# Two transformer layers: mixed attention, gated recurrence and seven-product feed-forward

A Trainium2 kernel in Tile, and a series of changes to it. Each change is traced through the code, then its result is given.

The kernel keeps the activations that feed its projections channel-major, splits their fp32 operands into two fp32r parts and forms each of those products with three matmuls (`mm3`). Attention runs as a list of generator units, four differential heads first and then four neighbourhood pairs, stepped in a software pipeline; `in_turn` chains the instructions given to it under one key in trace order. The feed-forward up-projection, `ffn_up`, walks a list `seq` of seven block products per `j`, plus `cg` and `cv` with context, with weight quarters made a few steps ahead by `make` and `quarters`, and results gathered from PSUM banks by `finish`. Tiles of one tag share a fixed number of slots, and the framework draws all data waits from the accesses it traces. Spills between phases go through DRAM tiles such as `att_s`, `g_s` and `x_s`.

## The inputs

The reference program's inputs, by name, type and shape:

~~~text
x: float32 [1, 1024, 1024]
c: float32 [1, 1024]
ctx: float32 [1, 256, 1024]
c_ctx: float32 [1024]
ada_w: float32 [2, 1024, 6144]
ada_b: float32 [2, 6144]
ln1_g: float32 [2, 1024]
ln1_b: float32 [2, 1024]
ln2_g: float32 [2, 1024]
ln2_b: float32 [2, 1024]
ffn_w_up: float32 [2, 1024, 5632]
ffn_conv_w: float32 [2, 3, 5632]
ffn_conv_b: float32 [2, 5632]
ffn_w_down: float32 [2, 2816, 1024]
att_w_in: float32 [1, 1024, 3072]
att_w_out: float32 [1, 1024, 1024]
diff_lq1: float32 [1, 64]
diff_lk1: float32 [1, 64]
diff_lq2: float32 [1, 64]
diff_lk2: float32 [1, 64]
diff_subln_g: float32 [1, 128]
na_rpb: float32 [1, 8, 15, 31]
rnn_w_in: float32 [1, 1024, 2048]
rnn_conv_w: float32 [1, 4, 1024]
rnn_conv_b: float32 [1, 1024]
rg_a_param: float32 [1, 2, 1024]
rg_wa: float32 [1, 2, 8, 128, 128]
rg_ba: float32 [1, 2, 8, 128]
rg_wx: float32 [1, 2, 8, 128, 128]
rg_bx: float32 [1, 2, 8, 128]
rnn_w_out: float32 [1, 1024, 1024]
~~~

## The kernel

This version passes the check below. Parts that the changes do not touch are left out, as marked.

~~~python
import itertools
from functools import partial
from contextlib import ExitStack
import numpy as np
import concourse.bass as bass
import concourse.tile as tile
from concourse import mybir
F32 = mybir.dt.float32
F32R = mybir.dt.float32r
AF = mybir.ActivationFunctionType
ALU = mybir.AluOpType
AX = mybir.AxisListType
PSUM = bass.MemoryType.PSUM
DRAM = bass.MemoryType.DRAM
P = 128
D = 1024
KD = D // P
TL = 1024
TC = 256
T = TL + TC
NT = T // P
NTL = TL // P
GW = 64
DFF = 2816
KF = DFF // P
ALPHA = float(np.float32((2 * 2) ** 0.25))
EPS = 1e-5
LAM0 = 0.8 - 0.6
NEG = -1e30
CHUNKS = ((0, 512), (512, 512), (1024, 256))
LCHUNKS = CHUNKS[:2]
KEEP = 2
KEEP_LAST = 3
FINISH = "PPPPMMDD"
C_LN = 0
C_FC = C_LN + 64
C_RC = C_FC + 352
C_RG = C_RC + 40
C_END = C_RG + 48
class Kernel:
    def __init__(self, nc, tc, es, a):
# ... lines 42 to 49 left out
        d = es.enter_context(tc.tile_pool(name="dram", bufs=1, space=DRAM))
        self.qk_s = [d.tile([P, T], F32, name=f"qk_s{i}", tag=f"qk_s{i}") for i in range(16)]
        self.v_s = d.tile([NT, P, D], F32, name="v_s", tag="v_s")
        self.att_s = d.tile([KD, P, T], F32, name="att_s", tag="att_s")
        self.g_s = d.tile([KF, P, T], F32, name="g_s", tag="g_s")
        self.x_s = [d.tile([NT, P, D], F32, name=f"x_s{i}", tag=f"x_s{i}") for i in range(3)]
        self.gate_s = d.tile([2, 2, KD, 2, P], F32, name="gate_s", tag="gate_s")
        self.r_s = d.tile([KD, P, TL], F32, name="r_s", tag="r_s")
    def pool(self, es, name, bufs, space=bass.MemoryType.SB, **kw):
        return es.enter_context(self.tc.tile_pool(name=name, bufs=bufs, space=space,
                                                  reuse_waits="tile", **kw))
    def ld(self, out, in_):
        i = self.nc.sync.dma_start(out=out, in_=in_)
        if self.ld_key:
            self.in_turn(self.ld_key, i)
    def st(self, out, in_):
        return self.nc.sync.dma_start(out=out, in_=in_)
    def in_turn(self, key, first, last=None):
        if key in self.turns:
            self.after(first, self.turns[key])
        self.turns[key] = last or first
    def after(self, ins, prev):
        self.tc.add_manual_dep(ins.ins, prev.ins.name, mybir.DependencyInfo(
            mybir.DependencyClass.NoSync, mybir.DependencyReason.DATA), reason="order")
    def split(self, raw, h, l, sub=None):
        self.cast = self.nc.scalar.copy(h, raw)
        (sub or self.nc.vector).tensor_sub(l, raw, h.bitcast(F32))
    def load_split(self, pool, src, shape, tag, rbufs, bufs, sub=None, cast=None):
        raw = pool.tile(shape, F32, name=tag + "r", tag=tag + "r", bufs=rbufs)
        h = pool.tile(shape, F32R, name=tag + "h", tag=tag + "q", bufs=bufs)
        l = pool.tile(shape, F32R, name=tag + "l", tag=tag + "q", bufs=bufs)
# ... lines 81 to 87 left out
    def weight(self, src, shape=(P, KD, P), sub=None, cast=None):
        return self.load_split(self.ring, src, list(shape), "w", 3, 6, sub or self.nc.gpsimd, cast)
    def mm3(self, out, a, b, first=True, last=True, **kw):
        mm = self.nc.tensor.matmul
        i = mm(out, a[0], b[0], start=first, stop=False, **kw)
        mm(out, a[0], b[1], start=False, stop=False, **kw)
        j = mm(out, a[1], b[0], start=False, stop=last, **kw)
        if self.pe_key:
            self.in_turn(self.pe_key, i, j)
    def bcast_row(self, tile_, row):
        self.ld(tile_, row.to_broadcast([P, row.shape[-1]]))
    def setup(self):
        nc, c, a = self.nc, self.const, self.a
        craw = c.tile([P, KD, 2], F32, name="craw")
        self.ld(craw, a["cc"])
        cs = c.tile([P, KD, 2], F32, name="cs")
        nc.scalar.activation(cs, craw, AF.Silu)
        self.s4 = c.tile([P, KD, 4], F32R, name="s4")
        nc.scalar.copy(self.s4[:, :, 0:2], cs)
        nc.vector.tensor_sub(self.s4[:, :, 2:4], cs, self.s4[:, :, 0:2].bitcast(F32))
        self.sel = c.tile([5, 2], F32, name="sel")
        self.ld(self.sel, a["sel"])
        self.ident = c.tile([P, P], F32, name="ident")
        self.cv = c.tile([P, C_END], F32, name="cv")
        self.mhalf = c.tile([P, 1], F32, name="mhalf")
        nc.gpsimd.memset(self.mhalf, -0.5)
        self.modc = [c.tile([P, 6, KD, 2], F32, name=f"modc{l}") for l in range(2)]
        self.modA = [c.tile([P, KD, 2], F32, name=f"modA{i}") for i in range(3)]
        self.modB = [c.tile([P, KD, 2], F32, name=f"modB{i}") for i in range(3)]
    def setup2(self, tmp):
# ... lines 118 to 120 left out
        lq = tmp.tile([P, 4, 64], F32, name="lq")
        self.ld(lq, a["lqk"].unsqueeze(0).to_broadcast([P, 4, 64]))
        self.gv = c.tile([P, 1], F32, name="gv")
        self.ld(self.gv, a["subln"])
        nc.vector.tensor_scalar_mul(self.gv, self.gv, 1.0 - LAM0)
        lp = tmp.tile([P, 2, 64], F32, name="lp")
        ls = c.tile([P, 2], F32, name="ls")
        self.nlam = c.tile([P, 1], F32, name="nlam")
# ... lines 129 to 133 left out
    def lnv(self, l, which):
        return self.cv[:, C_LN + (l * 4 + which) * 8:C_LN + (l * 4 + which) * 8 + 8]
    def fold(self, i, l_ln, ln, l_mod, sh, sc, n=2):
# ... lines 137 to 140 left out
        A, B = self.modA[i][:, :, :n], self.modB[i][:, :, :n]
# ... lines 142 to 144 left out
    def ada(self, pool, jobs, b):
        nc = self.nc
        nr = max(2 if l == 0 or part < 2 else 1 for l, part in jobs)
        rows = pool.tile([P, nr, D], F32, name="c_rows")
        self.ld(rows, self.a["c_rows"][:nr].unsqueeze(0).to_broadcast([P, nr, D]))
        nc.scalar.activation(rows, rows, AF.Silu)
        bias = pool.tile([P, 2, 6, KD], F32, name="ada_b")
        self.ld(bias, self.a["ada_b"])
        for l, part in jobs:
            n = 2 if l == 0 or part < 2 else 1
            assert n <= nr
            sums = pool.tile([P, KD, 2], F32, name="sums", tag="sums", bufs=2)
            for k in range(KD):
                w = self.ring.tile([P, D], F32, name="wr", tag="wr")
                self.ld(w, self.a["ada_w"][l, part, k])
                for s in range(n):
                    out = w if s == n - 1 else self.banks(b, w=D)
                    nc.vector.scalar_tensor_tensor(out, w, 1.0, rows[:, s], op0=ALU.mult, op1=ALU.mult,
                                                   accum_out=sums[:, k, s:s + 1])
                if k < KD - 1:
                    yield
            nc.vector.scalar_tensor_tensor(
                self.modc[l][:, part, :, :n], sums[:, :, :n], 1.0 if part in (1, 4) else 0.0,
                bias[:, l, part].unsqueeze(2).to_broadcast([P, KD, n]), op0=ALU.add, op1=ALU.add)
            if part in (2, 5):
                row = (pool.tile([KD, 2, P], F32, name="row", tag="row") if n == 2 else
                       self.ln.tile([P, 512], F32, name="m", tag="m", bufs=2)[:KD, :2 * P].rearrange(
                           "k (s c) -> k s c", s=2))
                ps = self.bank()[:KD, :n * P]
                for s in range(n):
                    nc.tensor.transpose(ps[:, s * P:(s + 1) * P], self.modc[l][:, part, :, s], self.ident)
                nc.scalar.copy(row[:, :n], ps.rearrange("k (s c) -> k s c", s=n))
                self.st(self.gate_s[l, part // 3, :, :n], row[:, :n])
            yield
    def rows_to_channels(self, pool, ps, bias, dsts):
        nc = self.nc
        rows = pool.tile([5, 512], F32, name="ada_rows", tag="ada_rows", bufs=2)
# ... lines 182 to 196 left out
    def alloc_h(self, es, **kw):
        pool = self.pool(es, "h", 1, **kw)
        self.hh = pool.tile([P, KD, T], F32R, name="hh")
        self.hl = pool.tile([P, KD, T], F32R, name="hl")
    def alloc_q(self, es, ctx):
        pool = self.pool(es, "hq", 1, side="right")
        two = lambda name, w=(KD // 2, 512): tuple(pool.tile([P, *w], F32R, name=name + i) for i in "hl")
# ... lines 204 to 207 left out
        self.m12 = [p12.tile([P, 512], F32, name=f"m12{k}", tag=f"m12{k}") for k in range(KD // 2)]
    def modulate_q(self, ys, t0, fold):
# ... lines 210 to 212 left out
        A, B = self.modA[fold], self.modB[fold]
        for k in range(KD):
# ... lines 215 to 218 left out
            m = (self.m12[k][:, c0:c0 + n] if raw else
                 self.ln.tile([P, 512], F32, name="m", tag="m", bufs=2)[:, :n])
# ... lines 221 to 227 left out
    def sums(self, es):
        nc, K = self.nc, range(KD // 2)
        f = lambda ap: ap.bitcast(F32)
        part = lambda n, k: tuple(f(i[:, k]) for i in self.q[n])
        es_t = ExitStack()
        pool = self.pool(es, "hq1", 1)
        tiles = {(n, k): pool.tile([P, 2, 512], F32R, name=n, tag=f"{n}{k}")
                 for n in ("t1", "t2", "t3", "t4") for k in K if n != "t4" or k < 2}
        pool_t = self.pool(es_t, "tq", 1)
        tmp = lambda: pool_t.tile([P, 512], F32, name="tq", tag="tq", bufs=2)
        def parts(n, k, t, sub):
            o = tiles[n, k]
            self.split(t, o[:, 0], o[:, 1], sub)
        def t2(k):
            t, (h, l) = tmp(), part("b11", k)
            nc.vector.tensor_add(t, self.m12[k], h)
            nc.vector.tensor_add(t, t, l)
            parts("t2", k, t, nc.vector)
            return t
        def t4(k, t):
            h, l = part("b21", k)
            nc.vector.tensor_sub(t, h, t)
            nc.vector.tensor_add(t, t, l)
            parts("t4", k, t, nc.gpsimd if k % 2 else nc.vector)
        for k in K:
            t, (h, l) = tmp(), part("b11", k)
            nc.vector.tensor_sub(t, self.m12[k], h)
            nc.vector.tensor_sub(t, t, l)
            parts("t1", k, t, nc.vector)
            t, (h, l) = self.m12[k], part("b22", k)
            nc.gpsimd.tensor_sub(t, h, t)
            nc.gpsimd.tensor_add(t, t, l)
        ts = [t2(0), t2(1)]
        for k in K:
            parts("t3", k, self.m12[k], nc.gpsimd)
        t4(0, ts[0])
        ts.append(t2(2))
        t4(1, ts[1])
        ts.append(t2(3))
        self.es12.close()
        pool = self.pool(es, "hq2", 1, side="right")
        for k in (2, 3):
            tiles["t4", k] = pool.tile([P, 2, 512], F32R, name="t4", tag=f"t4{k}")
            t4(k, ts[k])
        es_t.close()
        for n in ("t1", "t2", "t3", "t4"):
            self.q[n] = tuple([tiles[n, k][:, i] for k in K] for i in range(2))
    def block(self, out, w, c0, cn, more=()):
        more = iter(more)
        for k in range(KD):
            self.mm3(out, (w[0][:, k], w[1][:, k]),
                     (self.hh[:, k, c0:c0 + cn], self.hl[:, k, c0:c0 + cn]), k == 0, k == KD - 1)
            next(more, None)
    def qkv(self, esa):
        nc, a = self.nc, self.a
        with ExitStack() as es:
# ... lines 284 to 286 left out
            with ExitStack() as es1:
                vp = self.pool(es1, "vproj", 1)
                wv = []
                def w_v(half, k):
                    raw = self.ring.tile([P, 512], F32, name="wvr", tag="wr")
                    h = vp.tile([P, 512], F32R, name="wvh", tag=f"wvh{k}")
                    lo = vp.tile([P, 512], F32R, name="wvl", tag=f"wvl{k}")
                    self.ld(raw, a["w_v"][half, k])
                    self.split(raw, h, lo, nc.gpsimd)
                    wv.append((h, lo))
                def v_part(half, t, ps, ks):
# ... lines 298 to 301 left out
                    if k == KD - 1:
                        v = vp.tile([P, 512], F32, name="v", tag="v", bufs=2)
# ... lines 304 to 306 left out
                for q in range(4):
                    rows = self.banks(7)
                    for c in range(4):
                        raw = self.sets[0].tile([P, 2, 512], F32, name="ada_raw",
                                                tag=("kh0", "kh1", "kl0", "kl1", "v")[(4 * q + c) % 5])
                        w = [self.ring.tile([P, 2, 512], F32R, name="w" + i, tag="wq", bufs=6)
# ... lines 313 to 331 left out
                    for k in (2 * q, 2 * q + 1):
                        xr = self.sets[0].tile([P, T], F32, name="x_raw",
# ... lines 334 to 358 left out
            with ExitStack() as es1:
                qp = self.pool(es1, "qkproj", 1)
                more = self.ada(qp, [(0, p) for p in (2, 3, 4, 5)] + [(1, 0), (1, 1)], 0)
                cos = qp.tile([P, TL], F32, name="cos")
                sin = qp.tile([P, TL], F32, name="sin")
# ... lines 364 to 368 left out
                for n, i in enumerate((0, 4, 1, 5, 2, 6, 3, 7, 8, 12, 9, 13, 10, 14, 11, 15)):
# ... lines 370 to 379 left out
                    q = qp.tile([P, T], F32, name="q", tag="q")
# ... lines 381 to 387 left out
                    if i < 8:
                        rot = qp.tile([P, TL], F32, name="rot", tag="rot")
# ... lines 390 to 398 left out
    def heads(self, n, out, sub=None):
# ... lines 400 to 403 left out
        v = pool.tile([P, NT, P], F32, name="v", tag="v")
        out.append((parts, v))
        for m in range(2):
            rows = slice(m * 64, m * 64 + 64)
            qr = pool.tile([P, T], F32, name="qr", tag="qr")
            kr = pool.tile([P, T], F32, name="kr", tag="kr")
# ... lines 410 to 412 left out
            qs = pool.tile([P, T], F32R, name="qs", tag=f"qs{m}")
            kh = pool.tile([P, T], F32R, name="kh", tag=f"kh{m}")
            kl = pool.tile([P, T], F32R, name="kl", tag=f"kl{m}")
# ... lines 416 to 425 left out
        self.ld(v, self.v_s[:, :, n * P:(n + 1) * P].rearrange("t p e -> p t e"))
    def dve(self, ins):
        self.in_turn("att_dve", ins)
    def pl(self, ins):
        self.in_turn("att_pool", ins)
    def act(self, *args, **kw):
        self.in_turn("att_act", self.nc.scalar.activation(*args, **kw))
    def mm(self, *args, **kw):
        self.in_turn("att_pe", self.nc.tensor.matmul(*args, **kw))
    def turn(self, out, in_):
        self.in_turn("att_pe", self.nc.tensor.transpose(out, in_, self.ident))
    def room(self):
        self.rooms = self.rooms % 4 + 1
        i = self.rooms - 1
        return (self.pool_p if i < 2 else self.pool_a).tile([P, T], F32, name="p", tag=f"p{i % 2}")
    def scores(self, out, parts, tq, k0, n):
        qs, kh, kl = parts
        q = qs[:, tq:tq + P]
        self.mm(out, q, kh[:, k0:k0 + n], start=True, stop=False)
        self.mm(out, q, kl[:, k0:k0 + n], start=False, stop=True)
    def attention(self):
        with ExitStack() as es:
            self.pool_a = self.pool(es, "att", 1)
            d = self.diff
            n = NatAttention(self, d.heads)
            units = [(d, h, b) for h in range(4) for b in range(NTL + 1)]
            nd = len(units)
            units += [(n, h, j, m) for h in range(4) for j in range(NTL + 1) for m in range(2)
                      if j < NTL or m == 0]
            steps = [self.first] + [o.unit(*u) for o, *u in units[1:]]
            due = n.before = []
            def s(i, n=1):
                if 0 <= i < len(units):
                    for _ in range(n):
                        next(steps[i], None)
            def done(i):
                if 0 <= i < nd and units[i][2] == NTL:
                    due.append((i + (3 if i < nd - 1 else 6), units[i][0].finish(units[i][1])))
            def f(i, n=1):
                if due and due[0][0] <= i:
                    for _ in range(n):
                        if next(due[0][1], 0) == 0:
                            due.pop(0)
                            break
            for i in range(nd):
# ... lines 471 to 488 left out
            for i in range(nd, len(units) + 2):
# ... lines 490 to 494 left out
                if t >= nd:
                    s(t, 2)
                    f(i, 2)
                if i < len(units):
                    n.ahead(*units[i][1:])
                if i == nd:
                    s(nd - 1, 2)
                    done(nd - 1)
                elif t > nd:
                    s(t - 1, 2)
            n.finish()
    def turn_out(self, o, blk, scale, bank):
        st = self.pool_a.tile([P, T], F32, name="st", tag="st", bufs=1)
        for g0 in range(0, NT, 4):
            gn = min(4, NT - g0)
            ot = self.banks(next(bank), w=gn * P)
            for i in range(gn):
                self.turn(ot[:, i * P:(i + 1) * P], o[:, g0 + i])
            yield
            self.act(st[:, g0 * P:(g0 + gn) * P], ot, AF.Copy, scale=scale)
            if g0 + 4 >= NT:
                self.st(self.att_s[blk], st)
            yield
    def gates(self, pool, l, which, n):
        out = []
        for s in range(n):
            g = pool.tile([P, D], F32, name=f"g{s}")
# ... lines 522 to 525 left out
    def ln_vecs(self, pool, l, which):
        out = []
        for i in range(2):
            t_ = pool.tile([P, D], F32, name=f"lnv{i}")
            self.bcast_row(t_, self.a["lnv"][l * 4 + which * 2 + i:l * 4 + which * 2 + i + 1])
            out.append(t_)
        return out
    def ln_tile(self, pool, y, x, last):
        nc = self.nc
        s4 = pool.tile([P, 4], F32, name="s4", tag="s4", bufs=4)
# ... lines 536 to 545 left out
    def modulate(self, ys, t0, fold):
# ... lines 547 to 549 left out
        A, B = self.modA[fold], self.modB[fold]
        sl = slice(t0 * P, t0 * P + n)
        for k in range(KD):
# ... lines 553 to 555 left out
            m = self.ln.tile([P, 512], F32, name="m", tag="m", bufs=2)
# ... lines 557 to 561 left out
    def spare(self, which):
        which = itertools.cycle(which)
        self.bank = lambda: self.banks(next(which))
    def banks(self, i, n=1, w=None):
        return self.pb[:, i * 512:i * 512 + (w or n * 512)]
    def proj_ln(self, src, w, nk, l, which, nt, x_in, x_out, nx, fold, sizes, more=(), held={},
# ... lines 568 to 570 left out
        with ExitStack() as es:
# ... lines 572 to 577 left out
            for size in sizes:
# ... lines 579 to 587 left out
                for k in range(nk):
# ... lines 589 to 601 left out
                    else:
                        hl = (self.sets[0].tile([P, T], F32R, name="a", tag=("qs0", "kh0", "kl0")[k % 3])
                              if first else
                              self.aring.tile([P, T], F32R, name="a", tag=f"a{next(self.aslot)}"))
# ... lines 606 to 608 left out
                    else:
                        ar = (self.sets[0].tile([P, 512], F32, name="ar", tag=("qr", "kr", "v")[k % 3])
                              if first else
                              self.aring.tile([P, 512], F32, name="ar", tag="ar", bufs=3))
# ... lines 613 to 641 left out
                def norm(t):
                    x = pool.tile([P, D], F32, name="x", tag="x", bufs=3)
                    self.ld(x, x_in[t])
                    sums[t] = self.ln_tile(pool, ys[t], x, last(t))
                def rows(t):
                    nonlocal gb
                    gb = gb or self.ln_vecs(pool, l, which)
                    y = ys[t]
                    if last(t):
                        halves = [slice(i * 512, i * 512 + 512) for i in range(2)]
                        nm, rs = sums[t]
                        for hs in halves:
                            nc.vector.scalar_tensor_tensor(y[:, hs], y[:, hs], nm, gb[0][:, hs],
                                                           op0=ALU.add, op1=ALU.mult)
                        if FINISH[t] == "M":
                            for hs in halves:
                                nc.scalar.mul(y[:, hs], y[:, hs], rs)
                                nc.gpsimd.tensor_add(y[:, hs], y[:, hs], gb[1][:, hs])
                            self.st(x_out[t], y)
                            return
                        for hs in halves:
                            nc.vector.scalar_tensor_tensor(y[:, hs], y[:, hs], rs, gb[1][:, hs],
                                                           op0=ALU.mult, op1=ALU.add)
                            self.st(x_out[t][:, hs], y[:, hs])
                        return
                    xn = pool.tile([P, D], F32, name="xn", tag="xn", bufs=2)
                    (nc.vector if quarters and not units else nc.gpsimd).tensor_mul(xn, y, gb[0])
                    nc.gpsimd.tensor_add(xn, xn, gb[1])
                    self.st(x_out[t], xn)
                for (t, half), o in zip(group, acc):
                    hs = slice(half * 512, half * 512 + 512)
                    if half == 0:
                        ys[t] = self.ln.tile([P, T], F32, name="y", tag=f"y{t % 5}")[:, :D]
                    nc.vector.tensor_mul(ys[t][:, hs], o, gt[t >= NTL][:, hs])
                    if half == 1 and not units:
                        norm(t)
                if units:
                    for t in full:
                        norm(t)
                if not quarters:
                    for t in late:
                        rows(t)
# ... lines 684 to 702 left out
            def rest():
                for f in late:
                    f()
                es_rows.close()
# ... lines 707 to 710 left out
    def chain(self, left):
        while left:
            for _ in left[0]:
                yield
            left.pop(0)
    def conv(self, c, u, cvw):
        nc, n = self.nc, u.shape[-1]
        nc.scalar.activation(c, u, AF.Identity, scale=cvw[:, 1:2], bias=cvw[:, 3:4])
        nc.vector.scalar_tensor_tensor(c[:, 1:], u[:, :n - 1], cvw[:, 0:1], c[:, 1:],
                                       op0=ALU.mult, op1=ALU.add)
        nc.vector.scalar_tensor_tensor(c[:, :n - 1], u[:, 1:], cvw[:, 2:3], c[:, :n - 1],
                                       op0=ALU.mult, op1=ALU.add)
    def quarters(self, j, l, order):
        nc, half = self.nc, KD // 2
        have = {}
        def load(part):
            r = self.ring.tile([P, KD, P], F32, name="wr", tag="wr")
            self.ld(r, self.a["w_up"][l, part * KF + j])
            have[f"a{part + 1}1"], have[f"a{part + 1}2"] = r[:, :half], r[:, half:]
        load(0)
        if j > 1:
            load(1)
        yield
        def parts(x, sub):
            i = next(self.wslot)
            w = (self.ring.tile([P, 2, half, P], F32R, name="wq", tag="wq", bufs=6) if i < 6 else
                 self.aring.tile([P, T], F32R, name="aq", tag=f"a{i - 6}")[:, :D].rearrange(
                     "p (i k c) -> p i k c", i=2, k=half))
            self.split(x, w[:, 0], w[:, 1], sub)
            return w
        def tmp():
            return self.aring.tile([P, 512], F32, name="sq", tag="ar", bufs=3).rearrange(
                "p (k c) -> p k c", k=half)
        pl, dve = nc.gpsimd, nc.vector
        made = {"s1": ("a21", "a22", pl.tensor_add), "s2": ("s1", "a11", pl.tensor_sub),
                "s3": ("a11", "a21", pl.tensor_sub), "s4": ("a12", "s2", pl.tensor_sub)}
        def get(n):
            if n not in have and n[0] == "a":
                load(1)
            if n not in have:
                x, y, op = made[n]
                x, y = get(x), get(y)
                have[n] = tmp()
                op(have[n], x, y)
            return have[n]
        for n in order:
            yield n, parts(get(n), dve if n[0] == "a" else pl)
    SEVEN = {"p1": ("a11", "b11"), "p2": ("a12", "b21"), "p6": ("s2", "t2"), "p5": ("s1", "t1"),
             "p7": ("s3", "t3"), "p3": ("s4", "b22"), "p4": ("a22", "t4")}
    AHEAD = 4
    def ffn_up(self, l, nt, left, rows, lanes, jobs=()):
# ... lines 762 to 769 left out
        seq += [(j, i) for j in range(2)
                for i in (["p5", "p6", "p7", "p4"] if j in soon else ["p6", "p5", "p7", "p3", "p4"]) + cv]
        seq += [(j, i) for j in range(2, KF)
                for i in ["p1", "p2"] + cg + ["p6", "p5", "p7", "p3", "p4"] + cv]
        end = "cv" if ctx else "p4"
        wants = lambda i: {"cg": ("a11", "a12"), "cv": ("a21", "a22")}.get(i) or self.SEVEN[i][:1]
        with ExitStack() as es:
            self.spare((6, 7))
            more = iter(())
            making, made = {}, {}
            u, c, small = {}, {}, {}
            def make(j, names):
                if j not in making:
                    order = [w for jj, i in seq if jj == j for w in wants(i)]
                    if j in soon:
                        order[order.index("s4"):order.index("s4")] = ["s1", "s2"]
                        if not ctx and j == 0:
                            order = ["a11", "a12", "s1", "s2", "s3", "s4", "a22"]
                    making[j], made[j] = self.quarters(j, l, list(dict.fromkeys(order))), {}
                    next(making[j])
                while not all(i in made[j] for i in names):
                    k, w = next(making[j])
                    made[j][k] = w
                if j == 0 and not ctx and "s4" in names:
                    for k, w in making[j]:
                        made[j][k] = w
            def lane(i):
                return self.ln.tile([P, T], F32, name="lane", tag=f"y{lanes[i]}")
            def copy(ps):
                t_ = self.ln.tile([P, 512], F32, name="m", tag="m", bufs=2)
                nc.scalar.copy(t_, ps)
                return t_
            def chan(j, part):
                at = C_FC + (l * 44 + part * KF + j) * 4
                return self.cv[:, at:at + 4]
            def gate(j):
                if not ctx or j < 2:
                    c[j, 0] = lane(3)
                if ctx and j < 2:
                    self.conv(c[j, 0][:, TL:], self.banks(6 + j % 2)[:, :TC], chan(j, 0))
                self.conv(c[j, 0][:, :TL], u[j, 0][:, :TL], chan(j, 0))
                nc.scalar.activation(c[j, 0][:, :n], c[j, 0][:, :n], AF.Gelu_apprx_tanh)
            def finish(j, i):
                A, B, C = (self.banks(3 * (j % 2) + b) for b in range(3))
                X = self.banks(6 + j % 2)
                if i == "p1":
                    small[j, 1] = copy(A)
                elif i == "p2":
                    u[j, 0] = lane(j % 2)
                    nc.vector.tensor_add(u[j, 0][:, :512], B, small.pop((j, 1)))
                elif i == "cg":
                    if j > 1:
                        c[j, 0] = lane(3)
                        self.conv(c[j, 0][:, TL:], X[:, :TC], chan(j, 0))
                elif i == "p6":
                    small[j, 2] = copy(A)
                    if j in soon:
                        t_ = small.pop((j, 2))
                        nc.vector.tensor_add(t_, B, t_)
                        nc.vector.tensor_add(u[j, 0][:, 512:TL], C, t_)
                        gate(j)
                elif i == "p5":
                    small[j, 5] = copy(B if j in soon else C)
                elif i == "p7":
                    u[j, 1] = lane(2)
                    nc.vector.tensor_add(u[j, 1][:, 512:TL], A, small.pop((j, 5)))
                elif i == "p3":
                    if j not in soon:
                        nc.vector.tensor_add(u[j, 0][:, 512:TL], C, small.pop((j, 2)))
                        gate(j)
                elif i == "p4":
                    nc.scalar.copy(u[j, 1][:, :512], A)
                    c[j, 1] = lane(4)
                    self.conv(c[j, 1][:, :TL], u[j, 1][:, :TL], chan(j, 1))
                elif i == "cv":
                    self.conv(c[j, 1][:, TL:], X[:, TC:], chan(j, 1))
                if i == end:
                    g = u.pop((j, 0))
                    nc.vector.tensor_mul(g[:, :n], c.pop((j, 0))[:, :n], c.pop((j, 1))[:, :n])
                    u.pop((j, 1))
                    self.st(self.g_s[j, :, :n], g[:, :n])
                    del made[j], making[j]
            for at, (j, i) in enumerate(seq):
                for jj, ii in seq[at:at + self.AHEAD]:
                    make(jj, wants(ii))
                A, B, C = (self.banks(3 * (j % 2) + b) for b in range(3))
                X = self.banks(6 + j % 2)
                w = made[j]
                self.pe_key = "up" if at < 4 else None
                if at == 4:
                    for _ in left:
                        pass
                    rows()
                if at == 4 + len(soon):
                    self.sums(es)
                    if jobs:
                        more = self.ada(self.pool(es, "up", 1), jobs, 6)
                if i in ("cg", "cv"):
                    o = X[:, :TC] if i == "cg" else X[:, TC:]
                    for k in range(KD):
                        p = w[("a11", "a12") [k // half] if i == "cg" else ("a21", "a22")[k // half]]
                        self.mm3(o, (p[:, 0, k % half], p[:, 1, k % half]),
                                 (self.hc[0][:, k], self.hc[1][:, k]), k == 0, k == KD - 1)
                else:
                    o = {"p1": A, "p6": A, "p7": A, "p4": A, "p2": B, "p5": C, "p3": C}[i]
                    if j in soon and i == "p5":
                        o = B
                    wn, hn = self.SEVEN[i]
                    p, h = w[wn], self.q[hn]
                    begins = i in ("p1", "p2", "p5") or j in soon and i == "p3"
                    for k in range(half):
                        hk = [x[:, k] if hn[0] == "b" else x[k] for x in h]
                        self.mm3(o, (p[:, 0, k], p[:, 1, k]), hk,
                                 k == 0 and begins, k == half - 1, skip_group_check=True)
                        if at < 4 and at + k:
                            next(left, None)
                finish(j, i)
                if at >= 24 and i not in ("cg", "cv"):
                    next(more, None)
            for _ in more:
                pass
    def rnn(self, left):
# ... lines 892 to 896 left out
        t16 = lambda n: pool.tile([P, 16], F32, name=n)
# ... lines 898 to 914 left out
        big = lambda tag, bufs=1, w=T, dt=F32: pool.tile([P, w], dt, name=tag, tag=tag, bufs=bufs)
        px, py, pg = self.banks(0, w=T), self.banks(3, w=TL), self.banks(5, w=T)
        act = nc.scalar.activation
        def turn(*args, **kw):
            self.in_turn("rnn", act(*args, **kw))
        def lane(i, n):
            j = {0: 0, 1: 1, 4: 2}.get(i)
            if j is not None and n % 2:
                return self.aring.tile([P, T], F32, name="lane", tag=f"a{j}")
            return self.ln.tile([P, T], F32, name="lane", tag=f"y{i}")
        def dve(ins):
            self.in_turn("rnn_dve", ins)
        def gelu(n):
            yg = lane(4, n)[:, :TL]
            turn(yg, py, AF.Gelu_apprx_tanh)
            return yg
        def gates(n, g, xs, x, yg):
# ... lines 932 to 977 left out
            self.st(self.r_s[n], yg)
        def between(more, half, end):
            for k in range(KD):
                if k == KD // 2 - 1 and half or k == KD - 1 and end:
                    next(more)
                yield
# ... lines 984 to 986 left out
        for n in range(KD):
# ... lines 988 to 1020 left out
            raw = self.aring.tile([P, 512], F32, name="ar", tag="ar", bufs=3)
            g = [pool.tile([P, 4, P], F32R, name=f"wg{i}", tag=f"wg{i}") for i in range(2)]
# ... lines 1023 to 1026 left out
        def rest():
            with es:
                yield from more
        return rest(), held
    def run(self):
# ... lines 1032 to 1034 left out
        self.pb = self.pool(esa, "banks", 1, PSUM).tile([P, 8 * 512], F32, name="pb")
# ... lines 1036 to 1048 left out
        def begun():
            es0.close()
            self.alloc_q(esh, True)
# ... lines 1052 to 1062 left out
        def begun():
            es1.close()
            self.alloc_q(esh, False)
# ... lines 1066 to 1071 left out
class DiffAttention:
    def __init__(self, kn):
        self.kn = kn
        self.heads, self.outs = [], {}
        for _ in kn.heads(0, self.heads, kn.nc.vector):
            pass
        self.next = iter(())
    def ahead(self, h, b):
        kn = self.kn
        if b == 1:
            self.next = kn.heads(h + 1, self.heads)
            next(self.next)
        elif 1 < b < NTL:
            next(self.next, None)
    def unit(self, h, b):
# ... lines 1087 to 1089 left out
        small = lambda name, w: kn.pool_p.tile([P, w], F32, name=name, tag=name, bufs=4)
# ... lines 1091 to 1121 left out
        wT = pool.tile([P, T], F32, name="wT", tag="wT", bufs=2)
        def turn(g):
            pt = kn.banks((6, 7, 6)[g])
            w = min(4, nt * nk - 4 * g)
            for j in range(w):
                kn.turn(pt[:, j * P:(j + 1) * P], p[0][:, (4 * g + j) * P:(4 * g + j + 1) * P])
            return wT[:, 4 * g * P:(4 * g + w) * P], pt[:, :w * P]
# ... lines 1129 to 1134 left out
        if b == 0:
            self.outs[h] = pool.tile([P, NT, P], F32, name="o", tag="o", bufs=2)
        o = self.outs[h]
        rs = pool.tile([P, 2], F32, name="rs", tag="rs", bufs=2)
# ... lines 1139 to 1146 left out
        for t in range(nt):
            sq = pool.tile([P, P], F32, name="sq", tag="sq", bufs=2)
# ... lines 1149 to 1152 left out
        for t in range(nt):
            kn.pl(pl.tensor_scalar_mul(o[:, b + t], o[:, b + t], rs[:, t:t + 1]))
    def finish(self, h):
        return self.kn.turn_out(self.outs[h], h, self.kn.gv, itertools.repeat(6))
class NatAttention:
    plan = "hthhtttthht"
    def __init__(self, kn, heads):
        self.kn, self.pool = kn, kn.pool_a
        self.cm = self.pool.tile([P, GW], F32, name="cm")
        kn.ld(self.cm, kn.a["colmask"])
        self.heads, self.bias, self.outs = heads, {}, {}
        self.slot, self.pair = 0, 4
        self.due, self.unit_no, self.st = [], 0, None
        self.first = self.tables(0)
    def tables(self, pr):
        nc = self.kn.nc
        bt, bi = self.bias[pr] = [], []
        for m in range(2):
            b_ = self.pool.tile([P, 15, GW], F32, name="bt", tag=f"bt{m}", bufs=2)
            self.kn.ld(b_, self.kn.a["rpb"][2 * pr + m])
            bt.append(b_)
            yield
            pl = self.kn.pl
            pl(nc.gpsimd.tensor_add(b_, b_, self.cm.unsqueeze(1).to_broadcast([P, 15, GW])))
            yield
            i_ = self.pool.tile([P, 9, GW], F32, name="bi", tag=f"bi{m}", bufs=2)
            bi.append(i_)
            pl(nc.gpsimd.tensor_copy(i_, b_[:, 3:12]))
            pl(nc.gpsimd.tensor_scalar_add(i_[0:64, 8], i_[0:64, 8], NEG))
            pl(nc.gpsimd.tensor_scalar_add(i_[64:128, 0], i_[64:128, 0], NEG))
            yield
    def ahead(self, pr, j, m):
        if pr < 3 and (j, m) == (1, 0):
            self.next = {"h": self.kn.heads(5 + pr, self.heads), "t": self.tables(pr + 1)}
        i = 2 * j + m - 2
        if pr < 3 and 0 <= i < len(self.plan):
            next(self.next[self.plan[i]], None)
    @staticmethod
    def window(j):
        return (2 * j - 4, 9, 192) if 2 <= j <= 5 else (0 if j < 2 else 8, 8, 0)
    def unit(self, pr, j, m):
# ... lines 1194 to 1199 left out
        nm, ss, rr = (kn.pool_p.tile([P, 4], F32, name=s, tag=s, bufs=4)[:, :nu] for s in ("nm", "ss", "rr"))
        r0, nr, c0 = self.window(j)
        if j < NTL:
# ... lines 1203 to 1209 left out
            mx = kn.pool_p.tile([P, 2], F32, name="mx", tag="mx", bufs=4)
# ... lines 1211 to 1216 left out
        else:
            for u in range(4):
                kn.scores(ps[:, u * TC:(u + 1) * TC], parts[u % 2], TL + u // 2 * P, TL, TC)
            kn.dve(nc.vector.tensor_reduce(nm, ps.rearrange("p (u k) -> p u k", u=nu), axis=AX.X,
                                           op=ALU.max, negate=True))
        n = ps.shape[1]
        yield
        p = kn.room()
        for u in range(nu):
            sl = slice(u * n // nu, (u + 1) * n // nu)
            kn.act(p[:, sl], ps[:, sl], AF.Exp, bias=nm[:, u:u + 1], accum_out=ss[:, u:u + 1])
        kn.dve(nc.vector.reciprocal(rr, ss))
        yield
        pT = pool.tile([P, T], F32, name="wT", tag="wT", bufs=2)
        self.pair = 10 - self.pair
        ba, bb = kn.banks(self.pair), kn.banks(self.pair + 1)
        work = ((ba, 0, 4, 0), (bb, 4, 4 if j == NTL else 2, 4 * P if j == NTL else nr * GW))
        for pt, g0, gn, c0 in work:
            for g in range(gn):
                kn.turn(pt[:, g * P:(g + 1) * P], p[:, c0 + g * P:c0 + (g + 1) * P])
        if j < NTL and nr == 9:
            kn.turn(bb[:64, 2 * P:3 * P], p[:, 8 * GW:9 * GW])
        out = self.turned(bb, self.unit_no) if j < NTL else None
        self.unit_no += 1
        yield
        for pt, g0, gn, c0 in work:
            kn.act(pT[:, g0 * P:(g0 + gn) * P], pt[:, :gn * P], AF.Copy)
        if out:
            out()
        if j < NTL and nr == 9:
            kn.dve(nc.vector.tensor_copy(pT[:64, 6 * P:7 * P], bb[:64, 2 * P:3 * P]))
        yield
        if pr not in self.outs:
            self.outs[pr] = pool.tile([P, NT, P], F32, name="o", tag="o", bufs=2)
        o = self.outs[pr]
        if j == NTL:
            for u in range(4):
                for k in range(2):
                    kn.mm(ba[:, u * GW:(u + 1) * GW], pT[:, (2 * u + k) * P:(2 * u + k + 1) * P],
                          v[:, NTL + k, u % 2 * GW:(u % 2 + 1) * GW], start=k == 0, stop=k == 1)
            yield
            for u in range(4):
                kn.act(o[:, NTL + u // 2, u % 2 * GW:(u % 2 + 1) * GW], ba[:, u * GW:(u + 1) * GW],
                       AF.Copy, scale=rr[:, u:u + 1])
            self.due += [(self.unit_no, pr, t) for t in range(NTL, NT)]
            return
        seq = [(k, P, r0 // 2 + k) for k in range(4)] + [(4 + k, P, NTL + k) for k in range(2)]
        if nr == 9:
            seq.append((6, 64, r0 // 2 + 4))
        hs = slice(m * GW, m * GW + GW)
        po = ba[:, :GW]
        for k, (s, n, tb) in enumerate(seq):
            kn.mm(po, pT[:n, s * P:(s + 1) * P], v[:n, tb, hs], start=k == 0, stop=k == len(seq) - 1)
        yield
        kn.act(o[:, j, hs], po, AF.Copy, scale=rr)
        if m == 1:
            self.due.append((self.unit_no, pr, j))
    def turned(self, bank, now):
        if self.before or not self.due or self.due[0][0] > now:
            return None
        kn, (_, pr, t) = self.kn, self.due.pop(0)
        kn.turn(bank[:, 3 * P:], self.outs[pr][:, t])
        if t == 0:
            self.st = self.pool.tile([P, T], F32, name="st", tag="st", bufs=1)
        def move():
            kn.act(self.st[:, t * P:(t + 1) * P], bank[:, 3 * P:], AF.Copy)
            if t == NT - 1:
                kn.st(kn.att_s[4 + pr], self.st)
        return move
    def finish(self):
        bank = itertools.cycle((6, 7))
        while self.due:
            self.turned(self.kn.banks(next(bank)), self.unit_no)()
def _blocks(w, n):
    k, c = w.shape
    return np.ascontiguousarray(w.reshape(k // P, P, c // n, n).transpose(2, 1, 0, 3))
def _chan(v):
    v = v.reshape(-1, v.shape[-1] // P, P)
    return v.reshape(-1, P).T
def _layout(inp):
    f = {k: np.asarray(v) for k, v in inp.items()}
    o = {}
    lat, ctx = f["x"][0], f["ctx"][0]
    x = np.concatenate([lat, ctx], 0)
    o["x"] = np.ascontiguousarray(x.reshape(NT, P, D))
    o["xT"] = np.ascontiguousarray(x.T.reshape(KD, P, T).transpose(1, 0, 2))
    cc = np.stack([f["c"][0], f["c_ctx"]], -1)
# ... lines 1304 to 1356 left out
    o["cos"] = np.ascontiguousarray(np.tile(np.cos(ang), (2, 1)))
    o["sin"] = np.ascontiguousarray(np.tile(np.sin(ang) * sign, (2, 1)))
    return o
def kernel(**inputs):
# ... lines 1361 to 1365 left out
    a = {n: nc.dram_tensor(n, v.shape, mybir.dt.from_np(v.dtype), kind="ExternalInput").ap()
         for n, v in arrays.items()}
    out = nc.dram_tensor("out", (NTL, P, D), F32, kind="ExternalOutput").ap()
# ... lines 1369 to 1375 left out
~~~

## The check

Each version is built for the chip and then run in the instruction-level simulator with its race detector on. The run must end, and the outputs must be finite and agree with the reference within bounds. A version can fail by a data race (a PSUM bank conflict among them), a semaphore race, a deadlock, NaN or inf, wrong values, a read of memory that it has not written, or a refusal by the build. The simulator fills memory that was never written with NaN and refuses most reads of bytes that still belong to an earlier tile. Tile gives a tile its slot at its first write; tiles of one tag take their slots in the order in which the code first writes them, while other ready work may be reordered; a deadlock over slots is found when the kernel is built.

## Change 1, to the kernel above

~~~diff
--- before.py
+++ after.py
@@ -453,7 +453,7 @@
             units += [(n, h, j, m) for h in range(4) for j in range(NTL + 1) for m in range(2)
                       if j < NTL or m == 0]
             steps = [self.first] + [o.unit(*u) for o, *u in units[1:]]
-            due = n.before = []
+            due = []
             def s(i, n=1):
                 if 0 <= i < len(units):
                     for _ in range(n):
@@ -502,7 +502,6 @@
                     done(nd - 1)
                 elif t > nd:
                     s(t - 1, 2)
-            n.finish()
     def turn_out(self, o, blk, scale, bank):
         st = self.pool_a.tile([P, T], F32, name="st", tag="st", bufs=1)
         for g0 in range(0, NT, 4):
@@ -665,7 +664,7 @@
                             self.st(x_out[t][:, hs], y[:, hs])
                         return
                     xn = pool.tile([P, D], F32, name="xn", tag="xn", bufs=2)
-                    (nc.vector if quarters and not units else nc.gpsimd).tensor_mul(xn, y, gb[0])
+                    nc.gpsimd.tensor_mul(xn, y, gb[0])
                     nc.gpsimd.tensor_add(xn, xn, gb[1])
                     self.st(x_out[t], xn)
                 for (t, half), o in zip(group, acc):
@@ -1162,7 +1161,6 @@
         kn.ld(self.cm, kn.a["colmask"])
         self.heads, self.bias, self.outs = heads, {}, {}
         self.slot, self.pair = 0, 4
-        self.due, self.unit_no, self.st = [], 0, None
         self.first = self.tables(0)
     def tables(self, pr):
         nc = self.kn.nc
@@ -1226,6 +1224,9 @@
             sl = slice(u * n // nu, (u + 1) * n // nu)
             kn.act(p[:, sl], ps[:, sl], AF.Exp, bias=nm[:, u:u + 1], accum_out=ss[:, u:u + 1])
         kn.dve(nc.vector.reciprocal(rr, ss))
+        for u in range(nu):
+            sl = slice(u * n // nu, (u + 1) * n // nu)
+            kn.dve(nc.vector.tensor_scalar_mul(p[:, sl], p[:, sl], rr[:, u:u + 1]))
         yield
         pT = pool.tile([P, T], F32, name="wT", tag="wT", bufs=2)
         self.pair = 10 - self.pair
@@ -1236,57 +1237,34 @@
                 kn.turn(pt[:, g * P:(g + 1) * P], p[:, c0 + g * P:c0 + (g + 1) * P])
         if j < NTL and nr == 9:
             kn.turn(bb[:64, 2 * P:3 * P], p[:, 8 * GW:9 * GW])
-        out = self.turned(bb, self.unit_no) if j < NTL else None
-        self.unit_no += 1
         yield
         for pt, g0, gn, c0 in work:
             kn.act(pT[:, g0 * P:(g0 + gn) * P], pt[:, :gn * P], AF.Copy)
-        if out:
-            out()
         if j < NTL and nr == 9:
             kn.dve(nc.vector.tensor_copy(pT[:64, 6 * P:7 * P], bb[:64, 2 * P:3 * P]))
         yield
         if pr not in self.outs:
-            self.outs[pr] = pool.tile([P, NT, P], F32, name="o", tag="o", bufs=2)
+            self.outs[pr] = pool.tile([P, T], F32, name="o", tag="o", bufs=2)
         o = self.outs[pr]
         if j == NTL:
             for u in range(4):
+                hs, qs = slice(u % 2 * 64, u % 2 * 64 + 64), slice(u // 2 * P, u // 2 * P + P)
                 for k in range(2):
-                    kn.mm(ba[:, u * GW:(u + 1) * GW], pT[:, (2 * u + k) * P:(2 * u + k + 1) * P],
-                          v[:, NTL + k, u % 2 * GW:(u % 2 + 1) * GW], start=k == 0, stop=k == 1)
+                    kn.mm(ba[hs, qs], v[:, NTL + k, hs], pT[:, (2 * u + k) * P:(2 * u + k + 1) * P],
+                          start=k == 0, stop=k == 1)
             yield
-            for u in range(4):
-                kn.act(o[:, NTL + u // 2, u % 2 * GW:(u % 2 + 1) * GW], ba[:, u * GW:(u + 1) * GW],
-                       AF.Copy, scale=rr[:, u:u + 1])
-            self.due += [(self.unit_no, pr, t) for t in range(NTL, NT)]
+            kn.act(o[:, TL:], ba[:, :TC], AF.Copy)
+            kn.st(kn.att_s[4 + pr], o)
             return
         seq = [(k, P, r0 // 2 + k) for k in range(4)] + [(4 + k, P, NTL + k) for k in range(2)]
         if nr == 9:
             seq.append((6, 64, r0 // 2 + 4))
-        hs = slice(m * GW, m * GW + GW)
-        po = ba[:, :GW]
+        hs = slice(m * 64, m * 64 + 64)
+        po = bb[hs, 3 * P:]
         for k, (s, n, tb) in enumerate(seq):
-            kn.mm(po, pT[:n, s * P:(s + 1) * P], v[:n, tb, hs], start=k == 0, stop=k == len(seq) - 1)
+            kn.mm(po, v[:n, tb, hs], pT[:n, s * P:(s + 1) * P], start=k == 0, stop=k == len(seq) - 1)
         yield
-        kn.act(o[:, j, hs], po, AF.Copy, scale=rr)
-        if m == 1:
-            self.due.append((self.unit_no, pr, j))
-    def turned(self, bank, now):
-        if self.before or not self.due or self.due[0][0] > now:
-            return None
-        kn, (_, pr, t) = self.kn, self.due.pop(0)
-        kn.turn(bank[:, 3 * P:], self.outs[pr][:, t])
-        if t == 0:
-            self.st = self.pool.tile([P, T], F32, name="st", tag="st", bufs=1)
-        def move():
-            kn.act(self.st[:, t * P:(t + 1) * P], bank[:, 3 * P:], AF.Copy)
-            if t == NT - 1:
-                kn.st(kn.att_s[4 + pr], self.st)
-        return move
-    def finish(self):
-        bank = itertools.cycle((6, 7))
-        while self.due:
-            self.turned(self.kn.banks(next(bank)), self.unit_no)()
+        kn.act(o[hs, j * P:(j + 1) * P], po, AF.Copy)
 def _blocks(w, n):
     k, c = w.shape
     return np.ascontiguousarray(w.reshape(k // P, P, c // n, n).transpose(2, 1, 0, 3))
~~~

This change scales neighbourhood-attention probabilities by `rr` before transposing, makes the value matmuls produce channel-major output stored straight from `o`, drops `turned`, `finish` and `due` of `NatAttention`, and moves one `tensor_mul` to `nc.gpsimd`. Two things are to be checked: whether writing `bb[hs, 3 * P:]` leaves transposes sharing that bank intact until copied, and whether every block of `o` is written before `kn.st` reads it.

For `j < NTL` the transposes fill `bb` columns 0 to 255, and with `nr == 9` also 256 to 383. `po = bb[hs, 3 * P:]` is columns 384 to 511, so no byte is shared. Its first matmul has `start` true; the Trainium skill (PSUM — Partial Sum Buffer) states that this clears bits over the bank and the quadrants written, not data. For `j == NTL` the matmuls write `ba[hs, qs]` over transposed data, but the first reads block 0 of `pT`, which the one activation draining all of `ba` wrote, and `att_pe` keeps the others behind it.

`o` is `[P, T]`. Units (j, 0) and (j, 1) write rows 0 to 63 and 64 to 127 of block j, which for j 0 to 7 covers 1024 columns. The `j == NTL` unit, last of its `pr`, writes `o[:, TL:]` and then traces `kn.st`. `s(t - 1, 2)` ends units in rising order, so all 17 writers precede the store, which waits for them. Queries lie on partitions of `p`, so scaling by `rr` there normalises each row. The moved multiply touches only SBUF tiles.

Verdict: it passes the check.

Result: the version passed the check.

## Change 2, on top of change 1

~~~diff
--- before.py
+++ after.py
@@ -721,15 +721,13 @@
                                        op0=ALU.mult, op1=ALU.add)
     def quarters(self, j, l, order):
         nc, half = self.nc, KD // 2
-        have = {}
-        def load(part):
+        raw = []
+        for part in range(2):
             r = self.ring.tile([P, KD, P], F32, name="wr", tag="wr")
             self.ld(r, self.a["w_up"][l, part * KF + j])
-            have[f"a{part + 1}1"], have[f"a{part + 1}2"] = r[:, :half], r[:, half:]
-        load(0)
-        if j > 1:
-            load(1)
+            raw.append(r)
         yield
+        (a11, a12), (a21, a22) = ((r[:, :half], r[:, half:]) for r in raw)
         def parts(x, sub):
             i = next(self.wslot)
             w = (self.ring.tile([P, 2, half, P], F32R, name="wq", tag="wq", bufs=6) if i < 6 else
@@ -741,11 +739,10 @@
             return self.aring.tile([P, 512], F32, name="sq", tag="ar", bufs=3).rearrange(
                 "p (k c) -> p k c", k=half)
         pl, dve = nc.gpsimd, nc.vector
+        have = {"a11": a11, "a12": a12, "a21": a21, "a22": a22}
         made = {"s1": ("a21", "a22", pl.tensor_add), "s2": ("s1", "a11", pl.tensor_sub),
                 "s3": ("a11", "a21", pl.tensor_sub), "s4": ("a12", "s2", pl.tensor_sub)}
         def get(n):
-            if n not in have and n[0] == "a":
-                load(1)
             if n not in have:
                 x, y, op = made[n]
                 x, y = get(x), get(y)
@@ -782,16 +779,11 @@
                     order = [w for jj, i in seq if jj == j for w in wants(i)]
                     if j in soon:
                         order[order.index("s4"):order.index("s4")] = ["s1", "s2"]
-                        if not ctx and j == 0:
-                            order = ["a11", "a12", "s1", "s2", "s3", "s4", "a22"]
                     making[j], made[j] = self.quarters(j, l, list(dict.fromkeys(order))), {}
                     next(making[j])
                 while not all(i in made[j] for i in names):
                     k, w = next(making[j])
                     made[j][k] = w
-                if j == 0 and not ctx and "s4" in names:
-                    for k, w in making[j]:
-                        made[j][k] = w
             def lane(i):
                 return self.ln.tile([P, T], F32, name="lane", tag=f"y{lanes[i]}")
             def copy(ps):
~~~

This change makes `quarters` load both raw weight tiles up front for every `j` and removes the special order and early completion for `j == 0` without context. Two things are to be checked: whether the `wr` slots taken by the first two `quarters` can be freed without waiting on later-traced work, and whether the `ar` temporaries for `s1` to `s4` are first written in an order their releases permit.

`quarters` now takes two `wr` tiles before its first `yield`, so j = 0 and j = 1 want four; `weight` gives the tag 3 slots. The fourth tile holds `a21` and `a22` of j = 1. Both tiles of j = 0 stay until its `s3` reads `a11` and `a21`. The first tile of j = 1 stays until its own `s2`, which comes from `s1`, which reads the fourth tile.

`s3` is wanted only by `p7`. The removed test `not ctx and j == 0` sat inside `if j in soon`, where its `j == 0` would be needless if `soon` held 0 alone, so without context `soon` holds 1 besides 0. For such j the `seq +=` line lists p5, p6, p7, p4; `finish` at p6 reads p3's bank `C`, so p3 of both stands ahead of that list. `make` follows `seq`: `s1`, `s2`, `s4` of j = 0, the same of j = 1, then `s3` of j = 0. All are `ar` tiles, first written in that order.

The fourth load waits for `s3` of j = 0, that `s3` stands behind `s1` of j = 1, and this `s1` needs the fourth load. The circle is closed.

Verdict: it deadlocks.

Result: the version deadlocked.

~~~text
DeadlockException: Deadlock detected!
Tile wr_18326 (needed by I-18327, InstDMACopy from kernel.py::62) is waiting for a slot of tag 'wr' (without tag= or offset=, a tile's tag is its name) of pool 'ring' (bufs=3); all of that tag's slots are held by wr_18314, wr_18316, wr_18324.
If the tiles on a line above must be live at the same time, raise bufs= for their tag or give some of them another tag.
  line 1340, in kernel: with tile.TileContext(nc, schedule_with_timeline_sim=True) as tc:
~~~

## Change 3, on top of change 1

~~~diff
--- before.py
+++ after.py
@@ -664,7 +664,7 @@
                             self.st(x_out[t][:, hs], y[:, hs])
                         return
                     xn = pool.tile([P, D], F32, name="xn", tag="xn", bufs=2)
-                    nc.gpsimd.tensor_mul(xn, y, gb[0])
+                    (nc.vector if quarters and not units else nc.gpsimd).tensor_mul(xn, y, gb[0])
                     nc.gpsimd.tensor_add(xn, xn, gb[1])
                     self.st(x_out[t], xn)
                 for (t, half), o in zip(group, acc):
~~~

This change lets `rows` issue the `tensor_mul` into `xn` on `nc.vector` when `quarters` is set and `units` is not, keeping the following add on `nc.gpsimd`. Two things are to be checked: whether the add into `xn` waits for the product from the other engine, and whether the multiply's place among VectorE work closes no wait cycle over the two `xn` slots.

The multiply writes `xn`; `nc.gpsimd.tensor_add(xn, xn, gb[1])` reads and rewrites the same tile. That is a read after a write on one tile, so the framework draws an edge, and the edge becomes a semaphore wait. `self.st(x_out[t], xn)` waits for the add in the same way. `y` and `gb[0]` are full 128-partition SBUF tiles, so both inputs start in one quadrant, and the product per element is the same.

`xn` has `bufs=2`, so the third multiply waits for the release of one of the first two `xn`, which needs that tile's multiply, add and store. The multiply needs `y` and `gb[0]`, the add needs `gb[1]`, and the store needs the add; all are traced before the third multiply. `rows` passes the multiply to neither `in_turn` nor `after`, so no manual edge ties the multiply to later VectorE work. Tiles of the tag are first written in the order in which the code writes them, and here each release of an `xn` depends on earlier work only, so no circle can form over the two slots. `y` is still given up by the same multiply.

Verdict: it passes the check.

Result: the version passed the check.

## Change 4, on top of change 1

~~~diff
--- before.py
+++ after.py
@@ -859,7 +859,7 @@
                     for _ in left:
                         pass
                     rows()
-                if at == 4 + len(soon):
+                if at == 6:
                     self.sums(es)
                     if jobs:
                         more = self.ada(self.pool(es, "up", 1), jobs, 6)
@@ -871,11 +871,11 @@
                                  (self.hc[0][:, k], self.hc[1][:, k]), k == 0, k == KD - 1)
                 else:
                     o = {"p1": A, "p6": A, "p7": A, "p4": A, "p2": B, "p5": C, "p3": C}[i]
-                    if j in soon and i == "p5":
+                    if j < 2 and i == "p5":
                         o = B
                     wn, hn = self.SEVEN[i]
                     p, h = w[wn], self.q[hn]
-                    begins = i in ("p1", "p2", "p5") or j in soon and i == "p3"
+                    begins = i in ("p1", "p2", "p5") or j < 2 and i == "p3"
                     for k in range(half):
                         hk = [x[:, k] if hn[0] == "b" else x[k] for x in h]
                         self.mm3(o, (p[:, 0, k], p[:, 1, k]), hk,
~~~

This change replaces the tests on `soon` with constants, calling `sums` at step 6 and applying the bank and start rules for `p5` and `p3` to every `j < 2`. Two things are to be checked: whether `sums` fills `self.q` before any matmul reads `t1` to `t4` in both `ffn_up` calls, and whether `finish` reads the bank that `p5` wrote for each `j < 2`.

The `seq +=` line for `range(2)` lists neither p1 and p2 nor `cg`, though `gate` with context reads the `cg` product of j < 2. With context these 4 + 2 steps therefore stand ahead of it. Without context the p3 steps of j 0 and 1 follow the four, since the `j == 0` of `not ctx and j == 0` inside `if j in soon` would be needless if `soon` held 0 alone, and `finish` at p6 reads p3's bank for a j in `soon`. Those steps use `b11`, `b21`, `b22` or `hc`, so `sums` at step 6 precedes every reader of `t1` to `t4`.

`finish` still has `small[j, 5] = copy(B if j in soon else C)`. The `else` list p6, p5, p7, p3, p4 serves a j below 2 outside `soon`. For that j, p5 now goes to `B`, while the copy reads `C`, where this j has written nothing. `p7` adds that leftover into `u[j, 1][:, 512:TL]`.

p3 then starts its own group in `C` instead of accumulating onto p5, so `u[j, 0][:, 512:TL]` lacks p5 altogether. Tokens 512 to 1023 of that j, and token 511 through `conv`, are wrong in `g_s`, and the error travels to the output.

Verdict: it gives wrong values.

Result: the version gave wrong values.

~~~text
output 0 (1, 1024, 1024): relative error 3.976e-02 (under 2e-2 is asked for); farthest at (0, 661, 775): 0.7654985785484314 for -0.008303351700305939
~~~
